# A change to a kernel

A Trainium2 kernel in raw Bass. Each change is traced through the code before it is run; then its result is given, and at the end why.

## The inputs

From the reference program:

~~~python
D_MODEL = 2048
BATCH = 1
SEQ = 256
DEPTH = 2
MEM_LEN = 256
HEAD_DIM = 128
N_MIX_HEADS = 12
N_MEM_HEADS = 4
MIX_WIDTH = N_MIX_HEADS * HEAD_DIM
MEM_WIDTH = N_MEM_HEADS * HEAD_DIM
CAT_WIDTH = MIX_WIDTH + MEM_WIDTH
Q_LORA = 512
KV_LORA = 512
QK_NOPE = 128
QK_ROPE = 64
V_HEAD = HEAD_DIM
ROPE_THETA = 10000.0
Q_BLOCK = 128
MLA_MIX_IN = Q_LORA + KV_LORA + QK_ROPE
MLA_IN = MLA_MIX_IN + MEM_WIDTH
CONV_WIDTH = 4
CHUNK = 64
GDN_MIX_IN = 4 * MIX_WIDTH + 2 * N_MIX_HEADS
GDN_IN = GDN_MIX_IN + MEM_WIDTH
D_FF = 4 * D_MODEL
ALPHA = (2 * DEPTH) ** 0.25
BETA_INIT = (8 * DEPTH) ** -0.25
N_MLA = (DEPTH + 1) // 2
N_GDN = DEPTH // 2
LN_EPS = 1e-5
RMS_EPS = 1e-6
kernel_name = "hybrid_mla_gdn_deepnorm_memory"
_drawn_inputs = setup_inputs
def setup_inputs(seed: int = 0) -> dict:
    key = jax.random.key(seed)
    ks = jax.random.split(key, 24)
    f32 = jnp.float32
    nrm = lambda k, shape, scale: jax.random.normal(k, shape, f32) * scale
    gain = lambda k, shape: 1.0 + 0.02 * jax.random.normal(k, shape, f32)
    offset = jax.random.randint(ks[2], (BATCH, 1), 0, 1024, dtype=jnp.int32)
    positions = (offset + jnp.arange(SEQ, dtype=jnp.int32)[None, :]).astype(jnp.int32)
    dt = jnp.exp(jax.random.uniform(ks[11], (N_GDN, N_MIX_HEADS), f32, np.log(1e-3), np.log(1e-1)))
    return {
        "x": jax.random.normal(ks[0], (BATCH, SEQ, D_MODEL), f32),
        "mem": jax.random.normal(ks[1], (BATCH, MEM_LEN, D_MODEL), f32),
        "positions": positions,
        "mla_w_in": nrm(ks[3], (N_MLA, D_MODEL, MLA_IN), D_MODEL ** -0.5),
        "mla_q_norm": gain(ks[4], (N_MLA, Q_LORA)),
        "mla_w_uq": nrm(ks[5], (N_MLA, Q_LORA, N_MIX_HEADS * (QK_NOPE + QK_ROPE)), Q_LORA ** -0.5),
        "mla_kv_norm": gain(ks[6], (N_MLA, KV_LORA)),
        "mla_w_ukv": nrm(ks[7], (N_MLA, KV_LORA, N_MIX_HEADS * (QK_NOPE + V_HEAD)), KV_LORA ** -0.5),
        "gdn_w_in": nrm(ks[8], (N_GDN, D_MODEL, GDN_IN), D_MODEL ** -0.5),
        "gdn_conv": nrm(ks[9], (N_GDN, CONV_WIDTH, 3 * MIX_WIDTH), CONV_WIDTH ** -0.5),
        "gdn_a_log": jnp.log(jax.random.uniform(ks[10], (N_GDN, N_MIX_HEADS), f32, 1.0, 16.0)),
        "gdn_dt_bias": dt + jnp.log(-jnp.expm1(-dt)),
        "gdn_o_norm": gain(ks[12], (N_GDN, HEAD_DIM)),
        "mem_w_kv": nrm(ks[13], (DEPTH, D_MODEL, 2 * MEM_WIDTH), D_MODEL ** -0.5),
        "w_out": nrm(ks[14], (DEPTH, CAT_WIDTH, D_MODEL), CAT_WIDTH ** -0.5 * BETA_INIT),
        "ln1_g": gain(ks[15], (DEPTH, D_MODEL)),
        "ln1_b": nrm(ks[16], (DEPTH, D_MODEL), 0.02),
        "mlp_w1": nrm(ks[17], (DEPTH, D_MODEL, D_FF), D_MODEL ** -0.5),
        "mlp_w2": nrm(ks[18], (DEPTH, D_FF, D_MODEL), D_FF ** -0.5 * BETA_INIT),
        "ln2_g": gain(ks[19], (DEPTH, D_MODEL)),
        "ln2_b": nrm(ks[20], (DEPTH, D_MODEL), 0.02),
    }
def setup_inputs(seed=0):
    import zlib
    import numpy as np
    out = dict(_drawn_inputs(seed))
    spreads = {}
    factors = {'mla_q_norm': 8.0,
     'mla_kv_norm': 8.0,
     'gdn_o_norm': 29.021,
     'mem': 3.629,
     'mem_w_kv': 3.543}
    for name, (base, spread) in spreads.items():
        noise = np.random.default_rng([zlib.crc32(name.encode()), seed]).standard_normal(out[name].shape)
        drawn = base * np.exp(spread * noise) if base else spread * noise
        out[name] = __import__('jax').numpy.asarray(drawn.astype(out[name].dtype))
    for name, factor in factors.items():
        out[name] = (out[name] * factor).astype(out[name].dtype)
    return out
~~~

## The kernel

This version passes the check below. Parts that the changes do not touch are left out, as marked.

~~~python
from contextlib import ExitStack
import numpy as np
import concourse.bass as bass
from concourse import mybir
F32 = mybir.dt.float32
F32R = mybir.dt.float32r
BF16 = mybir.dt.bfloat16
I32 = mybir.dt.int32
ACT = mybir.ActivationFunctionType
ALU = mybir.AluOpType
AX = mybir.AxisListType
P = 128
D = 2048
S = 256
TT = S // P
KT = D // P
NH = 12
NM = 4
MIXW = NH * P
LORA = 512
ROPE = 64
HR = ROPE // 2
QKD = P + ROPE
# ... lines 24 to 31 left out
NRAW = 4
NSPLIT = 4
CK = 2
CN = 512
PANEL = KT // CK
GROUPS = FF // D
UP = D // CN
# ... lines 39 to 49 left out
STAGES = [
    ("memk0", 1, PANEL), ("memv0", 1, PANEL), ("cq", 1, PANEL), ("ckv", 1, PANEL), ("kr", 1, 1),
    ("qm0", 1, PANEL), ("qrope", 2, 2), ("qnope", 3, 2), ("knope", 3, 2), ("v", 3, 2),
    ("out0", UP, PANEL), ("mlp0", 2 * UP * GROUPS, PANEL),
# ... lines 54 to 57 left out
TURNS = [("mem0", 8), ("x", 8), ("cq", 2), ("ckv", 2), ("ln1_0", 8), ("mem1", 8), ("ln2_0", 8),
         *[(f"gdn{g}", 2) for g in range(HG)], ("ln1_1", 8)]
def positions(stages):
    at, n = {}, 0
    for name, k in stages:
        at[name] = n
        n += k
    return at, n
# ... lines 66 to 75 stand in the diff
    pass
def place(nc):
    b = Buffers()
    base = 16640
    end = 229344
# ... lines 81 to 85 left out
    b.raw, o = at("raw", [P, NRAW, CK, CN], F32, base)
    b.whi, o = at("whi", [P, NSPLIT, CK, CN], F32R, o)
    b.wlo, o = at("wlo", [P, NSPLIT, CK, CN], F32R, o)
    x_region = o
    b.xs, o = at("xs", [P, 2, KT, S], F32R, o)
    b.xh, b.xl = b.xs[:, 0], b.xs[:, 1]
    h_region = o
    b.hh, o = at("hh", [P, KT, S], F32R, o)
    b.hl, o = at("hl", [P, KT, S], F32R, o)
# ... lines 95 to 97 left out
    b.causal, o = at("causal", [P, TT, S], BF16, o)
# ... lines 99 to 135 left out
    b.kb, o = at("kb", quad, F32, o)
    b.kt, o = at("kt", quad, F32, o)
# ... lines 138 to 153 left out
    b.ch, o = at("ch", [P, 8, S], F32R, stage)
    b.cl, o = at("cl", [P, 8, S], F32R, o)
    b.qn, o = at("qn", [P, NH, S], F32, o)
    b.kn, o = at("kn", [P, NH, S], F32, o)
# ... lines 158 to 174 left out
    b.vrows, r = at("vrows", [P, TT, MIXW], F32, x_region)
    b.qrrow, r = at("qrrow", [P, TT, NH, ROPE], F32, r)
# ... lines 177 to 192 left out
        self.lo_ready = signal("lo_ready")
        self.chunk_used = signal("chunk_used")
        self.panel_free = signal("panel_free")
# ... lines 196 to 210 left out
        self.turn_f = signal("turn_f")
# ... lines 212 to 235 left out
        self.rot_done = signal("rot_done")
        self.rot_t = signal("rot_t")
        self.rot_out = signal("rot_out")
# ... lines 239 to 309 left out
        self.pt_out = signal("pt_out")
        self.o_done = signal("o_done")
        self.o_hi = signal("o_hi")
        self.o_lo = signal("o_lo")
        self.mem_part = [self.mem_part0, self.mem_part1, self.mem_part2, self.mem_part3]
        self.raw_ready = [self.raw_ready0, self.raw_ready1, self.raw_ready2, self.raw_ready3]
def build(nc, x, mem, positions_, mla_w_in, mla_q_norm, mla_w_uq, mla_kv_norm, mla_w_ukv, gdn_w_in, gdn_conv,
          gdn_a_log, gdn_dt_bias, gdn_o_norm, mem_w_kv, w_out, ln1_g, ln1_b, mlp_w1, mlp_w2, ln2_g, ln2_b, out):
    with ExitStack() as ctx:
        b = place(nc)
        sem = Semaphores(lambda name: ctx.enter_context(nc.semaphore(name)))
        quad_ps = [ctx.enter_context(nc.psum_tensor(f"quad{i}", [P, 4, 512], F32)) for i in range(2)]
        panel_ps = [quad_ps[i][:, 0:2, :] for i in range(2)]
        turn_ps = [quad_ps[0][:, 2 + i, :] for i in range(2)]
        pt_ps, o_ps = quad_ps[1][:, 2, :], quad_ps[1][:, 3, :]
        block = ctx.enter_context(nc.Block())
        scale_mla = float(QKD) ** -0.5
# ... lines 327 to 333 left out
        def _(sp):
            def load(c, src, off=0):
                slot = c % NRAW
                if c >= NRAW:
                    sp.wait_ge(sem.lo_ready, off + (c - NRAW + 1))
                inc = 32 // len(src)
                for dst, s in src:
                    sp.dma_start(dst(slot), s).then_inc(sem.raw_ready[slot], inc)
            def whole(w, kt, cols):
                return [(lambda slot: b.raw[:, slot],
                         w[kt * P:(kt + CK) * P, cols].rearrange("(t p) n -> p t n", p=P))]
# ... lines 345 to 370 left out
            def mlp(l, name):
                c0 = CHUNK_AT[name]
                with sp.Fori(0, GROUPS) as g:
                    for u in range(UP):
                        for ci in range(PANEL):
                            load(c0 + u * PANEL + ci,
                                 [(lambda slot: b.raw[:, slot],
                                   mlp_w1[l, ci * CK * P:(ci + 1) * CK * P, bass.ds(g * D + u * CN, CN)]
                                   .rearrange("(t p) n -> p t n", p=P))], g * GCH)
                    for u in range(UP):
                        for ci in range(PANEL):
                            load(c0 + (UP + u) * PANEL + ci,
                                 [(lambda slot: b.raw[:, slot],
                                   mlp_w2[l, bass.ds(g * D + ci * CK * P, CK * P), u * CN:(u + 1) * CN]
                                   .rearrange("(t p) n -> p t n", p=P))], g * GCH)
            for ci in range(PANEL):
                load(CHUNK_AT["memk0"] + ci, whole(mem_w_kv[0], ci * CK, slice(0, CN)))
                if ci == NRAW - 1:
                    small_inputs()
            panel(CHUNK_AT["memv0"], mem_w_kv[0], CN)
            panel(CHUNK_AT["cq"], mla_w_in[0], 0)
            panel(CHUNK_AT["ckv"], mla_w_in[0], LORA)
            load(CHUNK_AT["kr"], [(lambda slot: b.raw[:, slot].rearrange("p t (k c) -> p (t k) c", c=ROPE),
                                   mla_w_in[0, :, 2 * LORA:2 * LORA + ROPE].rearrange("(t p) n -> p t n", p=P))])
            panel(CHUNK_AT["qm0"], mla_w_in[0], 2 * LORA + ROPE)
            for name, w, width, nh, lo, hi in (("qrope", mla_w_uq, QKD, 6, P, QKD), ("qnope", mla_w_uq, QKD, 4, 0, P),
                                               ("knope", mla_w_ukv, 2 * P, 4, 0, P), ("v", mla_w_ukv, 2 * P, 4, P, 2 * P)):
# ... lines 398 to 406 stand in the diff
                    gain_rows(ln1_g[0:1, :], ln1_b[0:1, :])
                    sp.dma_start(b.mrow[:, :, :], mem[0].rearrange("(t p) n -> p t n", p=P)).then_inc(sem.mem_in, 16)
                panel(out_chunk("out0", u, 0), w_out[0], u * CN)
            mlp(0, "mlp0")
# ... lines 411 to 413 left out
            panel(CHUNK_AT["memv1"], mem_w_kv[1], CN)
            load(CHUNK_AT["ab"], [(lambda slot: b.raw[:, slot].rearrange("p t (k c) -> p (t k) c", c=ROPE),
                                   gdn_w_in[0, :, GDN_AB:GDN_AB + ROPE].rearrange("(t p) n -> p t n", p=P))])
            for g in range(HG):
                for i, n in enumerate("qkvz"):
                    panel(CHUNK_AT[f"{n}{g}"], gdn_w_in[0], i * MIXW + g * CN)
            panel(CHUNK_AT["qm1"], gdn_w_in[0], GDN_QM)
            for u in range(UP):
                if u == 2:
                    sp.wait_ge(sem.o_lo, NH + 2 * NM)
                    gain_rows(ln1_g[1:2, :], ln1_b[1:2, :])
                panel(CHUNK_AT["out1"] + u * PANEL, w_out[1], u * CN)
# ... lines 426 to 435 left out
        def _(pe):
            def panel_t(p, c0, chunks, ah, al, ready, off=0, poff=0, part=None):
                ps = panel_ps[p % 2]
                first, after = part or (0, chunks)
                if p >= 2 and first == 0:
                    pe.wait_ge(sem.panel_free, poff + (p - 1))
                for ci in range(first, after):
                    c = c0 + ci
                    slot = c % NSPLIT
                    pe.wait_ge(sem.lo_ready, off + (c + 1))
                    ready(ci)
                    for j in range(4):
                        o = ps[:, j // 2, (j % 2) * S:(j % 2 + 1) * S]
                        cols = slice(j * P, (j + 1) * P)
                        for k in range(CK):
                            kt = ci * CK + k
                            start = ci == 0 and k == 0 and j % 2 == 0
                            stop = ci == chunks - 1 and k == CK - 1
                            nc.tensor.matmul(o, b.whi[:, slot, k, cols], ah[:, kt, :], start=start, stop=False,
                                             skip_group_check=True)
                            nc.tensor.matmul(o, b.whi[:, slot, k, cols], al[:, kt, :], start=False, stop=False,
                                             skip_group_check=True)
                            last = nc.tensor.matmul(o, b.wlo[:, slot, k, cols], ah[:, kt, :], start=False,
                                                    stop=stop, skip_group_check=True)
                    last.then_inc(sem.chunk_used, 1)
            def panel_up(p, c0, ready, off=0, poff=0, part=None):
                ps = quad_ps[p % 2]
                first, after = part or (0, PANEL)
                if first == 0:
                    pe.wait_ge(sem.panel_free, poff + (p - 1))
                for ci in range(first, after):
                    c = c0 + ci
                    slot = c % NSPLIT
                    pe.wait_ge(sem.lo_ready, off + (c + 1))
# ... lines 470 to 484 left out
                    last.then_inc(sem.chunk_used, 1)
            def panel_r(p, c0, chunks, ah, al, ready, n=CN, ck=CK, off=0, poff=0, part=None, ends_rows=False,
                        at=None):
                ps = panel_ps[p % 2]
                first, after = part or (0, chunks)
                if p >= 2 and first == 0:
                    pe.wait_ge(sem.panel_free, poff + (p - 1))
                for ci in range(first, after):
                    c = at(ci) if at else c0 + ci
                    slot = c % NSPLIT
                    pe.wait_ge(sem.lo_ready, off + (c + 1))
                    ready(ci)
                    hi = b.whi[:, slot].rearrange("p t (k c) -> p (t k) c", c=CN * CK // ck)
                    lo = b.wlo[:, slot].rearrange("p t (k c) -> p (t k) c", c=CN * CK // ck)
                    for t in range(TT):
                        for k in range(ck):
                            kt = ci * ck + k
                            toks = slice(t * P, (t + 1) * P)
                            start = ci == 0 and k == 0
                            stop = ci == chunks - 1 and k == ck - 1
                            nc.tensor.matmul(ps[:, t, 0:n], ah[:, kt, toks], hi[:, k, 0:n], start=start, stop=False)
                            nc.tensor.matmul(ps[:, t, 0:n], ah[:, kt, toks], lo[:, k, 0:n], start=False, stop=False)
                            last = nc.tensor.matmul(ps[:, t, 0:n], al[:, kt, toks], hi[:, k, 0:n], start=False,
                                                    stop=stop)
                        if ends_rows and ci == chunks - 1 and t == 0:
                            last.then_inc(sem.half_rows, 1)
                    last.then_inc(sem.chunk_used, 1)
            def panel_short(p, c, ready):
                slot = c % NSPLIT
                pe.wait_ge(sem.panel_free, p - 1)
                pe.wait_ge(sem.lo_ready, c + 1)
# ... lines 516 to 524 left out
                last.then_inc(sem.chunk_used, 1)
# ... lines 526 to 533 left out
            def turn(g, src, kts, bank=None):
                ps = turn_ps[g % 2] if bank is None else bank
                if g >= 2:
                    pe.wait_ge(sem.turn_f, g - 1)
# ... lines 538 to 543 left out
            def after_turn(name, per=CK):
                return lambda ci: pe.wait_ge(sem.turn_lo, TURN_AT[name] + (ci + 1) * per // 2)
# ... lines 546 to 556 left out
            for k in range(2 * PANEL):
                if k < 2 * PANEL - 1:
                    first_turn(k + 1)
                if k < PANEL:
                    panel_t(PANEL_AT["memk0"], CHUNK_AT["memk0"], PANEL, b.hh, b.hl, after_turn("mem0"), part=(k, k + 1))
                else:
                    panel_r(PANEL_AT["memv0"], CHUNK_AT["memv0"], PANEL, b.hh, b.hl, after_turn("mem0"),
                            part=(k - PANEL, k - PANEL + 1))
            pe.wait_ge(sem.vec_in, 16 * 9)
            for i, rows in enumerate((P, 9 + CB, 3 * CB)):
                last = nc.tensor.transpose(pt_ps[:, i * P:i * P + rows], b.vrow[0:rows, i, :], b.ident[0:rows, 0:rows])
            last.then_inc(sem.vec_t, 1)
            panel_r(PANEL_AT["cq"], CHUNK_AT["cq"], PANEL, b.xh, b.xl, after_turn("x"))
            panel_r(PANEL_AT["ckv"], CHUNK_AT["ckv"], PANEL, b.xh, b.xl, after_turn("x"))
            pe.wait_ge(sem.c_norm, 1)
            for k in range(2):
                turn(TURN_AT["cq"] + k, b.cqrow, 2 * k)
            panel_short(PANEL_AT["kr"], CHUNK_AT["kr"], after_turn("x", KT))
            panel_t(PANEL_AT["qm0"], CHUNK_AT["qm0"], PANEL, b.xh, b.xl, after_turn("x"), part=(0, 1))
            pe.wait_ge(sem.vcol_set, 1)
            pe.wait_ge(sem.panel_free, PANEL_AT["kr"] + 1)
            short_rows(b.kcol, sem.kr_t)
            panel_t(PANEL_AT["qm0"], CHUNK_AT["qm0"], PANEL, b.xh, b.xl, after_turn("x"), part=(1, PANEL))
            pe.wait_ge(sem.c_norm, 2)
            for k in range(2):
                turn(TURN_AT["ckv"] + k, b.ckvrow, 2 * k)
            pe.wait_ge(sem.rot_done, 1)
            for t in range(TT):
# ... lines 585 to 603 stand in the diff
                        last = nc.tensor.transpose(
                            pt_ps[:, (i * TT + t) * P:(i * TT + t + 1) * P],
                            b.qrrow[:, t, 2 * pair:2 * pair + 2, :].rearrange("p a c -> p (a c)"), b.ident[:, :])
                last.then_inc(sem.rot_t, 1)
            def scores(n, causal, q, k, rope):
# ... lines 609 to 611 left out
                if causal:
                    nc.tensor.matmul(ps[:, :], b.identb[:, :], b.causal[:, :, :].rearrange("p t s -> p (t s)"),
                                     start=True, stop=False, skip_group_check=True)
                for t in range(TT):
                    toks = slice(t * P, (t + 1) * P)
                    nk = P * (t + 1) if causal else S
                    last = nc.tensor.matmul(ps[:, t * S:t * S + nk], q[:, toks], k[:, 0:nk], start=not causal and t == 0,
                                            stop=not rope, skip_group_check=True)
                    if rope:
                        half, pair = rope
                        last = nc.tensor.matmul(ps[:, t * S:t * S + nk], b.qrt[:, pair, toks], b.krt[:, half, 0:nk],
# ... lines 623 to 629 stand in the diff
                    pe.wait_ge(sem.pt_out, n)
                for i, (kb, t) in enumerate(key_blocks(n)):
                    last = nc.tensor.transpose(pt_ps[:, i * P:(i + 1) * P],
                                               b.prob[:, n % 2, t, kb * P:(kb + 1) * P], b.ident[:, :])
                last.then_inc(sem.pt_done, 1)
            def values(n, v):
                pe.wait_ge(sem.pt_out, n + 1)
                if n >= 1:
                    pe.wait_ge(sem.o_lo, n)
                blocks = key_blocks(n)
                for kb in range(TT):
                    tiles = [t for k, t in blocks if k == kb]
                    i = blocks.index((kb, tiles[0])) * P
# ... lines 643 to 649 stand in the diff
                        scores(n0 + i, heads[i]["causal"], heads[i]["q"], heads[i]["k"], heads[i]["rope"])
                    between(i)
                    if 2 <= i < n + 2:
# ... lines 653 to 665 stand in the diff
                panel_r(PANEL_AT["out1"], CHUNK_AT["out1"], PANEL, b.hh, b.hl,
                        lambda ci: pe.wait_ge(sem.o_lo, NH + NM + max(0, 2 * ci + 2 - NH)), part=(ci, ci + 1))
            def out1_step(i):
                if i < NH // CK:
                    out1_chunk(i)
                if i == 1:
                    pe.wait_ge(sem.a_o, HG * NC)
                if i == 2:
                    pe.wait_ge(sem.panel_free, PANEL_AT["qm1"] + 1)
# ... lines 675 to 684 stand in the diff
            def norm_turns(name, n, first, after):
                for k in range(first, after):
                    if k < 2:
                        pe.wait_ge(sem.ln_first, 2 * n + k + 1)
                    else:
                        pe.wait_ge(sem.ln_n, 2 * 3 * n + 2 * (k // 2))
                    turn(TURN_AT[name] + k, b.z, 2 * k)
            def mlp(l, name, turned, n, after_chunk=None):
                p0, c0 = PANEL_AT[name], CHUNK_AT[name]
                for k in range(PANEL // 2):
                    norm_turns(turned, n, 2 * k, 2 * k + 2)
                    panel_up(p0, c0, after_turn(turned), part=(k, k + 1))
                mlp_group(l, name, turned, 0, PANEL // 2)
                with pe.Fori(1, GROUPS - (after_chunk is not None)) as g:
                    mlp_group(l, name, turned, g)
                if after_chunk is not None:
                    mlp_group(l, name, turned, GROUPS - 1, after_chunk=after_chunk)
            def mlp_group(l, name, turned, g, done=0, after_chunk=None):
                p0, c0 = PANEL_AT[name], CHUNK_AT[name]
                off, poff = g * GCH, g * 2 * UP
                for u in range(UP):
                    panel_up(p0 + u, c0 + u * PANEL, after_turn(turned), off, poff,
                             part=(done if u == 0 else 0, PANEL))
                for u in range(UP):
                    parts = [(0, PANEL)] if after_chunk is None or u < UP - 1 else [(i, i + 1) for i in range(PANEL)]
                    for part in parts:
                        panel_r(p0 + UP + u, c0 + (UP + u) * PANEL, PANEL, b.hh, b.hl,
                                lambda ci: pe.wait_ge(sem.hid_lo, g * UP + (GROUPS * UP * l + ci * CK // UP + 1)),
# ... lines 713 to 745 left out
            def beside(g, i0, n=1):
                for i in range(i0, i0 + n):
                    if i < PANEL:
                        panel_r(PANEL_AT[f"z{g}"], CHUNK_AT[f"z{g}"], PANEL, b.xh, b.xl, after_turn("ln2_0"),
                                part=(i, i + 1))
# ... lines 751 to 753 left out
            def gdn(g):
# ... lines 755 to 757 left out
                for t in tiles:
                    pe.wait_ge(sem.kn_set, g + 1)
                    if g:
                        pe.wait_ge(sem.turn_f, TURN_AT[f"gdn{g}"])
# ... lines 762 to 764 left out
                for t in tiles:
# ... lines 766 to 768 left out
                    each(lambda h, o, s_: nc.tensor.transpose(o, b.kb[:, t, h, :], b.ident[:, :]), side_ps[t], sem.p_kbt)
# ... lines 770 to 868 left out
            pe.wait_ge(sem.panel_free, PANEL_AT["ab"] + 1)
# ... lines 870 to 873 left out
            pe.wait_ge(sem.turn_f, TURN_AT["gdn0"])
# ... lines 875 to 892 left out
            pe.wait_ge(sem.turn_lo, TURN_AT[f"gdn{HG - 1}"])
            pe.wait_ge(sem.panel_free, PANEL_AT["out1"])
# ... lines 895 to 901 left out
        def _(act):
            def split(c, off=0):
                slot = c % NRAW
                uses = chunk_uses(slot, c)
                act.wait_ge(sem.raw_ready[slot], off * (32 // NRAW) + 32 * uses)
                if c >= NSPLIT:
                    act.wait_ge(sem.chunk_used, off + (c - NSPLIT + 1))
                nc.scalar.activation(b.whi[:, c % NSPLIT], b.raw[:, slot], ACT.Copy).then_inc(sem.hi_ready, 1)
            fed = [0]
            def feed(k):
                for _ in range(k):
                    if fed[0] < CHUNKS:
                        split(fed[0])
                        fed[0] += 1
            def panel_end(name, i=0, off=0):
                chunks = {n: c for n, _, c in STAGES}[name]
                c = CHUNK_AT[name] + (i + 1) * chunks
                act.wait_ge(sem.chunk_used, off + c)
            def banks(name, i=0):
                return panel_ps[(PANEL_AT[name] + i) % 2]
            def split_turn(g, dst, kt):
                act.wait_ge(sem.turn_f, g + 1)
                nc.scalar.activation(dst[:, kt:kt + 2, :].rearrange("p k s -> p (k s)"), b.xf[:, g % 2, :],
                                     ACT.Copy).then_inc(sem.turn_hi, 1)
            def take_t(name, i, dst, h0, scale):
                panel_end(name, i)
                for j in range(2):
                    last = nc.scalar.activation(dst[:, h0 + 2 * j:h0 + 2 * j + 2, :].rearrange("p k s -> p (k s)"),
                                                banks(name, i)[:, j, :], ACT.Copy, scale=scale)
                last.then_inc(sem.panel_free, 1)
# ... lines 932 to 956 left out
            last.then_inc(sem.panel_free, 1)
# ... lines 958 to 961 left out
            for name, dst in (("cq", b.cqrow), ("ckv", b.ckvrow)):
                if name == "ckv":
                    feed(PANEL)
                panel_end(name)
                for t in range(TT):
                    last = nc.scalar.activation(dst[:, t, :], banks(name)[:, t, :], ACT.Copy)
                last.then_inc(sem.panel_free, 1)
            for k in range(2):
                split_turn(TURN_AT["cq"] + k, b.ch, 2 * k)
            feed(1)
            panel_end("kr")
            nc.scalar.activation(b.kcol[:, :, :].rearrange("p a s -> p (a s)"), banks("kr")[:, 0, :], ACT.Copy).then_inc(sem.panel_free, 1)
            act.wait_ge(sem.kr_t, 1)
            nc.scalar.activation(b.krow[:, :, :, :].rearrange("p t a c -> p (t a c)"), pt_ps[:, 0:S],
                                 ACT.Copy).then_inc(sem.kr_rows, 1)
            feed(PANEL)
            take_t("qm0", 0, b.qm, 0, scale_mem)
            for k in range(2):
                split_turn(TURN_AT["ckv"] + k, b.ch, 4 + 2 * k)
            act.wait_ge(sem.rot_t, 1)
            act.wait_ge(sem.krt_zero, 1)
            for i in range(2):
# ... lines 984 to 1009 stand in the diff
            def exps(n):
                act.wait_ge(sem.bias_set, n + 1)
                if n >= 2:
                    act.wait_ge(sem.pt_done, n - 1)
                for t in range(TT):
                    last = nc.scalar.activation(b.prob[:, n % 2, t, :], turn_ps[n % 2][:, t * S:(t + 1) * S], ACT.Exp,
                                                bias=b.mx[:, n % 2, t:t + 1], accum_out=b.sums[:, n % 2, t:t + 1])
                last.then_inc(sem.exp_done, 1)
            def probs_out(n):
# ... lines 1019 to 1030 stand in the diff
                        probs_out(i - 2)
                    if i < n0 + n:
# ... lines 1033 to 1042 stand in the diff
                    c = slice(j * CN, (j + 1) * CN)
                    nc.scalar.activation(b.z[:, t, c], b.z[:, t, c], ACT.Identity, bias=b.nmr[:, t:t + 1],
                                         scale=b.rs[:, t:t + 1]).then_inc(sem.ln_n, 1)
            def norm(k, name):
                for j in range(1, 4):
                    norm_block(k, j)
                    for i in (2 * j - 2, 2 * j - 1):
                        split_turn(TURN_AT[name] + i, b.xh, 2 * i)
                for i in (6, 7):
                    split_turn(TURN_AT[name] + i, b.xh, 2 * i)
            def mlp_group(l, name, g, last_group=False, after_split=None):
                c0, off = CHUNK_AT[name], g * GCH
                for u in range(2 * UP):
                    splits = PANEL - NSPLIT if last_group and u == 2 * UP - 1 else PANEL
                    for j in range(splits if u >= UP else PANEL - 1):
                        split(c0 + NSPLIT + u * PANEL + j, off)
                        if after_split is not None and u == 2 * UP - 1:
# ... lines 1060 to 1062 left out
                    panel_end(name, u, off)
                    m = UP * GROUPS * l + u
                    if m:
                        act.wait_ge(sem.panel_free, g * 2 * UP + (PANEL_AT[name] + u))
                    nc.scalar.activation(b.low[:, :, :], quad_ps[(PANEL_AT[name] + u) % 2][:, :, S:2 * S],
                                         ACT.Copy).then_inc(sem.low_out, 1)
                    split(c0 + NSPLIT + u * PANEL + PANEL - 1, off)
                    act.wait_ge(sem.sq_done, g * UP + (m + 1))
                    nc.scalar.activation(b.hh[:, 4 * u:4 * u + 4, :].rearrange("p k s -> p (k s)"),
                                         b.relu[:, u % 2, :], ACT.Copy).then_inc(sem.hid_hi, 1)
# ... lines 1073 to 1082 left out
            act.wait_ge(sem.chunk_used, CHUNK_AT["memk1"])
# ... lines 1084 to 1100 left out
            last.then_inc(sem.panel_free, 1)
            feed(1)
            panel_end("ab")
            nc.scalar.activation(b.abcol[:, :, :].rearrange("p a s -> p (a s)"), banks("ab")[:, 0, :], ACT.Copy).then_inc(sem.panel_free, 1)
            act.wait_ge(sem.ab_t, 1)
            nc.scalar.activation(b.arow[:, :, :], pt_ps[:, 0:S].rearrange("p (t c) -> p t c", t=TT)[:, :, 0:2 * NH],
                                 ACT.Copy).then_inc(sem.ab_rows, 1)
# ... lines 1108 to 1133 left out
            def rows_out(g, i):
# ... lines 1135 to 1140 left out
                last.then_inc(sem.panel_free, 1)
                if i == 2:
                    return
                act.wait_ge(sem.panel_free, PANEL_AT["qkv"[i] + str(g)] + 1)
# ... lines 1145 to 1150 left out
            def z_rows(g):
# ... lines 1152 to 1156 left out
                last.then_inc(sem.panel_free, 1)
                act.wait_ge(sem.panel_free, PANEL_AT[f"z{g}"] + 1)
                nc.scalar.activation(b.th[:, :, :].rearrange("p h s -> p (h s)"),
                                     b.zr[:, :, :, :].rearrange("p t h c -> p (t h c)"), ACT.Tanh).then_inc(sem.z_tanh, 1)
            def bank_out(dst, t, ps, then, scale=1.0):
                nc.scalar.activation(dst[:, t].rearrange("p h c -> p (h c)"), ps[t][:, :], ACT.Copy,
                                     scale=scale).then_inc(then, 1)
            side_ps = [pt_ps, o_ps]
            def gdn(g):
# ... lines 1166 to 1196 left out
                for t in range(TT):
                    act.wait_ge(sem.p_w, n0 + t + 1)
                    bank_out(b.wt, t, turn_ps, sem.a_w, scale=-1.0)
                z_rows(g)
                for j in range(NC):
# ... lines 1202 to 1205 left out
                    nc.scalar.activation(b.orow[r, j // 2].rearrange("p h c -> p (h c)"), side_ps[j // 2][r, :],
                                         ACT.Copy).then_inc(sem.a_o, 1)
# ... lines 1208 to 1242 left out
        def _(dve):
# ... lines 1244 to 1248 left out
            def split(c, off=0):
                dve.wait_ge(sem.hi_ready, off + (c + 1))
                nc.vector.tensor_tensor(b.wlo[:, c % NSPLIT], b.raw[:, c % NRAW], b.whi[:, c % NSPLIT].bitcast(F32),
                                        ALU.subtract).then_inc(sem.lo_ready, 1)
            fed = [0]
            def feed(k):
                for _ in range(k):
                    if fed[0] < CHUNKS:
                        split(fed[0])
                        fed[0] += 1
            def turn_out(g, kt, gain=None, bias=None, bank=None):
# ... lines 1260 to 1263 left out
                if gain is None:
                    nc.vector.tensor_copy(b.xf[:, g % 2, :], ps[:, :]).then_inc(sem.turn_f, 1)
# ... lines 1266 to 1274 left out
                last.then_inc(sem.turn_f, 1)
# ... lines 1276 to 1331 left out
            def row_norm(i, name, row):
                dve.wait_ge(sem.panel_free, PANEL_AT[name] + 1)
# ... lines 1334 to 1340 left out
            row_norm(0, "cq", b.cqrow)
            feed(PANEL)
            for k in range(2):
                turn_out(TURN_AT["cq"] + k, 2 * k, gain=lambda kt: vcol(1, kt))
            row_norm(1, "ckv", b.ckvrow)
            feed(1)
# ... lines 1347 to 1353 stand in the diff
                    dve.wait_ge(sem.exp_done, n - 1)
                nc.vector.tensor_reduce(b.mx[:, n % 2, :], turn_ps[n % 2][:, :].rearrange("p (t s) -> p t s", t=TT), AX.X,
                                        ALU.max, negate=True).then_inc(sem.bias_set, 1)
            def divide(n):
                dve.wait_ge(sem.exp_done, n + 1)
                link(nc.vector.reciprocal(b.rinv[:, n % 2, :], b.sums[:, n % 2, :]))
                for t in range(TT):
                    last = nc.vector.tensor_scalar(b.prob[:, n % 2, t, :], b.prob[:, n % 2, t, :],
                                                   b.rinv[:, n % 2, t:t + 1], None, ALU.mult)
# ... lines 1363 to 1369 stand in the diff
                for i in range(n0, n0 + n + 3):
                    if i < n0 + n:
                        maxima(i)
                    if n0 <= i - 1 < n0 + n:
                        divide(i - 1)
                    at(i - n0)
                    if i - 3 >= n0:
                        head_lo(i - 3)
                    if fed_from <= i - n0 < fed_from + fed_steps:
                        feed(1)
            def add(name, u, t, c, first):
                ps = panel_ps[(PANEL_AT[name] + u) % 2][:, t, :]
# ... lines 1382 to 1385 left out
            def panel_cols(u):
                return slice(u % UP * CN, (u % UP + 1) * CN)
            def all_used(name, u, g):
                if name == "out0":
                    dve.wait_ge(sem.chunk_used, out_chunk(name, u, PANEL - 1) + 1)
                    return
                chunks = {n: c for n, _, c in STAGES}[name]
                dve.wait_ge(sem.chunk_used, g * GCH + (CHUNK_AT[name] + (u + 1) * chunks))
            def add_rows(name, u, g=0, first=True, stats=True):
# ... lines 1395 to 1397 left out
                last.then_inc(sem.panel_free, 1)
                if not stats:
                    return
                dve.wait_ge(sem.panel_free, g * 2 * UP + (PANEL_AT[name] + u + 1))
                for t in range(TT):
                    nc.vector.bn_stats(b.stats[:, t, u % UP, :], b.z[:, t, panel_cols(u)])
            def last_rows(name, u, halves, g=0, first=True):
                for t in range(TT):
# ... lines 1406 to 1410 left out
                    if t == TT - 1:
                        nc.vector.engine_nop().then_inc(sem.panel_free, 1)
# ... lines 1413 to 1418 left out
            def norm_first(n):
                dve.wait_ge(sem.ln_rs, n + 1)
                for i in range(2):
                    for t in range(TT):
                        c = slice(i * S, (i + 1) * S)
# ... lines 1424 to 1428 left out
            def residual(n, i):
# ... lines 1430 to 1434 left out
                c = slice(i % 2 * (D // 2), (i % 2 + 1) * (D // 2))
                zc = b.z[:, i // 2 % 2, c]
                ins = nc.vector.tensor_tensor(zc, zc, b.gb[:, i // 4, c], ALU.mult if i < 4 else ALU.add)
                if i == 3:
                    steps[0] += 1
# ... lines 1440 to 1447 stand in the diff
            feed(PANEL - 1)
            add_rows("out0", 2)
            feed(1)
            feed(PANEL - 1)
            last_rows("out0", UP - 1, 1)
            feed(1)
            norm_first(0)
            def norm_out(name, l, which, splits=False):
                def gained(i):
                    g = TURN_AT[name] + i
                    dve.wait_ge(sem.turned, g + 1)
                    dve.wait_ge(sem.turn_lo, g - 1)
                    for k in range(2):
                        kt = 2 * i + k
                        c = slice(k * S, (k + 1) * S)
# ... lines 1463 to 1465 left out
                    last.then_inc(sem.turn_f, 1)
                def low(i):
                    g = TURN_AT[name] + i
# ... lines 1469 to 1479 left out
            def mlp_group(l, name, g, first=False, stats=False, last_group=False, after_split=None):
                c0, off = CHUNK_AT[name], g * GCH
                for u in range(2 * UP):
# ... lines 1483 to 1490 left out
                    if u < UP:
# ... lines 1492 to 1495 left out
                        nc.vector.tensor_tensor(s_.rearrange("p (k s) -> p k s", s=S),
                                                quad_ps[(PANEL_AT[name] + u) % 2][:, :, 0:S], b.low[:, :, :],
                                                ALU.add).then_inc(sem.panel_free, 1)
                        dve.wait_ge(sem.panel_free, g * 2 * UP + (PANEL_AT[name] + u + 1))
# ... lines 1500 to 1590 left out
            def heads(x_):
# ... lines 1592 to 1599 left out
            def unit_rows(g):
# ... lines 1601 to 1604 left out
                times(b.kb[:, :, :, :], b.kr[:, :, :, :], per_head(b.beta, g)).then_inc(sem.kb_set, 1)
            def gdn(g):
# ... lines 1607 to 1617 left out
                dve.wait_ge(sem.panel_free, PANEL_AT[f"v{g}"] + 1)
# ... lines 1619 to 1687 left out
                nc.vector.tensor_reduce(b.ss[:, 2, :], heads(b.nt), AX.X, ALU.add).then_inc(sem.o_ss, 1)
# ... lines 1689 to 1749 left out
        def _(pool):
# ... lines 1751 to 1804 left out
            nc.gpsimd.engine_nop().then_inc(sem.rot_done, 1)
            for k in range(2):
                turn_lo(TURN_AT["ckv"] + k, b.ch, b.cl, 4 + 2 * k)
            pool.wait_ge(sem.panel_free, PANEL_AT["qnope"])
            for t in range(TT):
                ins = rotate(b.qrrow[:, t, :, 0:HR], b.qrrow[:, t, :, HR:ROPE], t, NH, b.qrrow[:, t, :, 0:HR],
                             b.qrrow[:, t, :, HR:ROPE])
                ins.then_inc(sem.rot_done, 1)
                pool.wait_ge(sem.rot_done, 2 + t)
# ... lines 1814 to 1897 left out
~~~

## The check

Each version is built for the chip and then run in the instruction-level simulator with its race detector on. The run must end, and the outputs must be finite and agree with the reference within bounds. A version can fail by a data race, a semaphore race, a deadlock, NaN or inf, wrong values, a read of memory that it has not written, or a refusal by the build. The simulator fills memory that was never written with NaN and refuses most reads of bytes that still belong to an earlier tile.

## Change 1, to the kernel above

~~~diff
--- before.py
+++ after.py
@@ -66,10 +66,18 @@
 PANEL_AT, PANELS = positions([(n, p) for n, p, _ in STAGES])
 CHUNK_AT, CHUNKS = positions([(n, p * c) for n, p, c in STAGES])
 TURN_AT, NTURNS = positions(TURNS)
-def out_chunk(name, u, ci):
+OUT0_ORDER = list(range(NH // CK, PANEL)) + list(range(NH // CK))
+def out_chunk(name, u, i):
     if u < 2:
-        return CHUNK_AT[name] + 2 * ci + u
-    return CHUNK_AT[name] + u * PANEL + ci
+        return CHUNK_AT[name] + 2 * i + u
+    return CHUNK_AT[name] + u * PANEL + i
+def head_tile(n):
+    return NH + n if n < NM else n - NM
+LATENT_STEPS = {0: [("qrope", 0), ("qrope", 1)], 1: [("qnope", 0), ("qnope", 1)], 2: [("qnope", 2), ("knope", 0)],
+                3: [("knope", 1), ("knope", 2)], 4: [("v", 0)], 5: [("v", 1)], 6: [("v", 2)]}
+OUT0_STEP = len(LATENT_STEPS)
+OUT0_BESIDE = NH + NM + 3 - OUT0_STEP
+ROTATED_STEPS = [3, 6, 9]
 def chunk_uses(slot, c):
     return (c - slot) // NRAW + 1
 class Buffers:
@@ -398,9 +406,9 @@
                 for i in range(NH // nh):
                     for ci in range(2):
                         load(CHUNK_AT[name] + 2 * i + ci, heads_of(w[0], ci * CK, width, i * nh, nh, lo, hi))
-            for ci in range(PANEL):
+            for i, ci in enumerate(OUT0_ORDER):
                 for u in range(2):
-                    load(out_chunk("out0", u, ci), whole(w_out[0], ci * CK, slice(u * CN, (u + 1) * CN)))
+                    load(out_chunk("out0", u, i), whole(w_out[0], ci * CK, slice(u * CN, (u + 1) * CN)))
             for u in range(2, UP):
                 if u == 3:
                     sp.wait_ge(sem.o_lo, NH + NM)
@@ -585,19 +593,18 @@
                 last = nc.tensor.transpose(pt_ps[:, t * P:(t + 1) * P],
                                            b.krot[:, t].rearrange("p a c -> p (a c)"), b.ident[:, :])
             last.then_inc(sem.rot_t, 1)
-            for i in range(2):
-                panel_r(PANEL_AT["qrope"] + i, CHUNK_AT["qrope"] + 2 * i, 2, b.ch, b.cl, after_turn("cq"), n=6 * ROPE)
-            for i in range(3):
-                panel_t(PANEL_AT["qnope"] + i, CHUNK_AT["qnope"] + 2 * i, 2, b.ch, b.cl, after_turn("cq"))
-            for i in range(3):
-                panel_t(PANEL_AT["knope"] + i, CHUNK_AT["knope"] + 2 * i, 2, b.ch[:, 4:8, :], b.cl[:, 4:8, :],
-                        after_turn("ckv"))
-            for i in range(3):
-                panel_r(PANEL_AT["v"] + i, CHUNK_AT["v"] + 2 * i, 2, b.ch[:, 4:8, :], b.cl[:, 4:8, :],
-                        after_turn("ckv"))
-            pe.wait_ge(sem.rot_done, 3)
-            for g in range(3):
-                pe.wait_ge(sem.rot_out, g + 1)
+            def latent_panel(name, i):
+                p, c = PANEL_AT[name] + i, CHUNK_AT[name] + 2 * i
+                if name == "qrope":
+                    panel_r(p, c, 2, b.ch, b.cl, after_turn("cq"), n=6 * ROPE)
+                elif name == "qnope":
+                    panel_t(p, c, 2, b.ch, b.cl, after_turn("cq"))
+                elif name == "knope":
+                    panel_t(p, c, 2, b.ch[:, 4:8, :], b.cl[:, 4:8, :], after_turn("ckv"))
+                else:
+                    panel_r(p, c, 2, b.ch[:, 4:8, :], b.cl[:, 4:8, :], after_turn("ckv"))
+            def turn_rotated(g):
+                pe.wait_ge(sem.rot_done, 3)
                 for i in range(2):
                     for t in range(TT):
                         pair = 2 * g + i
@@ -623,7 +630,7 @@
                                                 start=False, stop=True, skip_group_check=True)
                 last.then_inc(sem.scored, 1)
             def key_blocks(n):
-                return [(kb, t) for kb in range(TT) for t in range(TT) if n >= NH or t >= kb]
+                return [(kb, t) for kb in range(TT) for t in range(TT) if not NM <= n < NM + NH or t >= kb]
             def turn_probs(n):
                 pe.wait_ge(sem.norm_done, n + 1)
                 if n >= 1:
@@ -643,7 +650,7 @@
                     last = nc.tensor.matmul(o_ps[:, tiles[0] * P:S], v(kb), b.probt[:, n % 2, i:i + len(tiles) * P],
                                             start=kb == 0, stop=kb == TT - 1, skip_group_check=True)
                 last.then_inc(sem.o_done, 1)
-            def attention(n0, heads, between):
+            def attention(n0, heads, between, after=lambda i: None):
                 n = len(heads)
                 for i in range(n + 3):
                     if i < n:
@@ -653,13 +660,41 @@
                         turn_probs(n0 + i - 2)
                     if i >= 3:
                         values(n0 + i - 3, heads[i - 3]["v"])
-            pe.wait_ge(sem.rot_out, 4)
+                    after(i)
             pe.wait_ge(sem.const_set, 2)
-            pe.wait_ge(sem.panel_free, PANEL_AT["out0"])
             def out0_chunk(j):
-                u, ci = j % 2, j // 2
-                panel_r(PANEL_AT["out0"] + u, None, PANEL, b.hh, b.hl, lambda ci: pe.wait_ge(sem.o_lo, 2 * ci + 2),
-                        part=(ci, ci + 1), at=lambda ci: out_chunk("out0", u, ci))
+                u, i = j % 2, j // 2
+                if j == 0:
+                    pe.wait_ge(sem.panel_free, PANEL_AT["out0"])
+                ci = OUT0_ORDER[i]
+                pe.wait_ge(sem.o_lo, max(0, 2 * ci + 2 - NH) if ci >= NH // CK else NM + 2 * ci + 2)
+                p = PANEL_AT["out0"] + u
+                if i == 0:
+                    pe.wait_ge(sem.panel_free, p - 1)
+                c = out_chunk("out0", u, i)
+                slot = c % NSPLIT
+                pe.wait_ge(sem.lo_ready, c + 1)
+                for t in range(TT):
+                    for k in range(CK):
+                        kt = ci * CK + k
+                        toks = slice(t * P, (t + 1) * P)
+                        o = panel_ps[p % 2][:, t, :]
+                        nc.tensor.matmul(o, b.hh[:, kt, toks], b.whi[:, slot, k, :], start=i == 0 and k == 0, stop=False)
+                        nc.tensor.matmul(o, b.hh[:, kt, toks], b.wlo[:, slot, k, :], start=False, stop=False)
+                        last = nc.tensor.matmul(o, b.hl[:, kt, toks], b.whi[:, slot, k, :], start=False,
+                                                stop=i == PANEL - 1 and k == CK - 1)
+                last.then_inc(sem.chunk_used, 1)
+            def latent_step(i):
+                for name, k in LATENT_STEPS.get(i, []):
+                    latent_panel(name, k)
+                if i >= OUT0_STEP:
+                    out0_chunk(i - OUT0_STEP)
+            def rotated_step(i):
+                if i in ROTATED_STEPS:
+                    g = ROTATED_STEPS.index(i)
+                    pe.wait_ge(sem.pt_out, i - 1)
+                    turn_rotated(g)
+                    pe.wait_ge(sem.rot_out, g + 2)
             def out1_chunk(ci):
                 if 2 * ci >= 2 * GH:
                     pe.wait_ge(sem.turn_lo, TURN_AT["ln1_1"])
@@ -675,10 +710,10 @@
                     turn_rows(HG - 1, [panel_ps[PANEL_AT["qm1"] % 2][:, k, :] for k in range(2)])
             mem_heads = [dict(causal=False, q=b.qm[:, h, :], k=b.km[:, h, :], rope=None,
                               v=lambda kb, h=h: b.vm[:, kb, h * P:(h + 1) * P]) for h in range(NM)]
-            attention(0, [dict(causal=True, q=b.qn[:, h, :], k=b.kn[:, h, :], rope=(h % 2, h // 2),
-                               v=lambda kb, h=h: b.vrows[:, kb, h * P:(h + 1) * P]) for h in range(NH)] + mem_heads,
-                      lambda i: out0_chunk(i - 5) if i >= 5 else None)
-            for j in range(NH + NM - 2, 2 * PANEL):
+            attention(0, mem_heads + [dict(causal=True, q=b.qn[:, h, :], k=b.kn[:, h, :], rope=(h % 2, h // 2),
+                                           v=lambda kb, h=h: b.vrows[:, kb, h * P:(h + 1) * P]) for h in range(NH)],
+                      latent_step, rotated_step)
+            for j in range(OUT0_BESIDE, 2 * PANEL):
                 out0_chunk(j)
             for u in range(2, UP):
                 panel_r(PANEL_AT["out0"] + u, out_chunk("out0", u, 0), PANEL, b.hh, b.hl, lambda ci: None, ends_rows=u == UP - 1)
@@ -984,26 +1019,23 @@
                 r = slice(i * ROPE, (i + 1) * ROPE)
                 last = nc.scalar.activation(b.krt[r, i, :], pt_ps[r, 0:S], ACT.Copy)
             last.then_inc(sem.rot_out, 1)
-            for i in range(2):
+            def latent_out(name, i):
                 feed(2)
-                panel_end("qrope", i)
-                for t in range(TT):
-                    last = nc.scalar.activation(b.qrrow[:, t, 6 * i:6 * i + 6, :].rearrange("p h c -> p (h c)"),
-                                                banks("qrope", i)[:, t, 0:6 * ROPE], ACT.Copy, scale=scale_mla)
+                if name == "qnope":
+                    take_t(name, i, b.qn, 4 * i, scale_mla)
+                    return
+                if name == "knope":
+                    take_t(name, i, b.kn, 4 * i, 1.0)
+                    return
+                panel_end(name, i)
+                for t in range(TT):
+                    if name == "qrope":
+                        last = nc.scalar.activation(b.qrrow[:, t, 6 * i:6 * i + 6, :].rearrange("p h c -> p (h c)"),
+                                                    banks(name, i)[:, t, 0:6 * ROPE], ACT.Copy, scale=scale_mla)
+                    else:
+                        last = nc.scalar.activation(b.vrows[:, t, i * CN:(i + 1) * CN], banks(name, i)[:, t, :], ACT.Copy)
                 last.then_inc(sem.panel_free, 1)
-            for i in range(3):
-                feed(2)
-                take_t("qnope", i, b.qn, 4 * i, scale_mla)
-            for i in range(3):
-                feed(2)
-                take_t("knope", i, b.kn, 4 * i, 1.0)
-            for i in range(3):
-                feed(2)
-                panel_end("v", i)
-                for t in range(TT):
-                    last = nc.scalar.activation(b.vrows[:, t, i * CN:(i + 1) * CN], banks("v", i)[:, t, :], ACT.Copy)
-                last.then_inc(sem.panel_free, 1)
-            for g in range(3):
+            def rotated_out(g):
                 act.wait_ge(sem.rot_t, g + 2)
                 nc.scalar.activation(b.qrt[:, 2 * g:2 * g + 2, :].rearrange("p k s -> p (k s)"), pt_ps[:, :],
                                      ACT.Copy).then_inc(sem.rot_out, 1)
@@ -1019,12 +1051,12 @@
                 act.wait_ge(sem.pt_done, n + 1)
                 if n >= 2:
                     act.wait_ge(sem.o_done, n - 1)
-                width = 2 * S if n >= NH else 2 * S - P
+                width = 2 * S - P if NM <= n < NM + NH else 2 * S
                 nc.scalar.activation(b.probt[:, n % 2, 0:width], pt_ps[:, 0:width], ACT.Copy).then_inc(sem.pt_out, 1)
             def head_hi(n):
                 act.wait_ge(sem.o_done, n + 1)
-                nc.scalar.activation(b.hh[:, n if n < KT else n - NM, :], o_ps[:, 0:S], ACT.Copy).then_inc(sem.o_hi, 1)
-            def attention(n0, n, fed_from, fed_steps, at=lambda i: None):
+                nc.scalar.activation(b.hh[:, head_tile(n % KT), :], o_ps[:, 0:S], ACT.Copy).then_inc(sem.o_hi, 1)
+            def attention(n0, n, fed_from, fed_steps, at=lambda i: None, after=lambda i: None):
                 for i in range(n0, n0 + n + 3):
                     at(i - n0)
                     if n0 <= i - 2 < n0 + n:
@@ -1033,10 +1065,17 @@
                         exps(i)
                     if i - 3 >= n0:
                         head_hi(i - 3)
+                    after(i - n0)
                     if fed_from <= i - n0 < fed_from + fed_steps:
                         feed(1)
-            attention(0, NH + NM, 5, NH + NM - 2)
-            feed(UP * PANEL - (NH + NM - 2))
+            def latent_step(i):
+                for name, k in LATENT_STEPS.get(i, []):
+                    latent_out(name, k)
+            def rotated_step(i):
+                if i in ROTATED_STEPS:
+                    rotated_out(ROTATED_STEPS.index(i))
+            attention(0, NH + NM, OUT0_STEP, OUT0_BESIDE, latent_step, rotated_step)
+            feed(UP * PANEL - OUT0_BESIDE)
             def norm_block(k, j):
                 act.wait_ge(sem.ln_nmr, k + 1)
                 for t in range(TT):
@@ -1347,7 +1386,6 @@
             feed(PANEL)
             for k in range(2):
                 turn_out(TURN_AT["ckv"] + k, 2 * k, gain=lambda kt: vcol(1, 4 + kt))
-            feed(2 * (2 + 3 + 3 + 3))
             def maxima(n):
                 dve.wait_ge(sem.scored, n + 1)
                 if n >= 2:
@@ -1363,7 +1401,7 @@
                 last.then_inc(sem.norm_done, 1)
             def head_lo(n):
                 dve.wait_ge(sem.o_hi, n + 1)
-                kt = n if n < KT else n - NM
+                kt = head_tile(n % KT)
                 nc.vector.tensor_tensor(b.hl[:, kt, :], o_ps[:, 0:S], b.hh[:, kt, :].bitcast(F32),
                                         ALU.subtract).then_inc(sem.o_lo, 1)
             def attention(n0, n, fed_from, fed_steps, at=lambda i: None):
@@ -1440,8 +1478,8 @@
                     ins.then_inc(sem.dve_step, 1)
                 if i == 7:
                     ins.then_inc(sem.z_ready, 1)
-            attention(0, NH + NM, 5, NH + NM - 2)
-            feed(1)
+            attention(0, NH + NM, OUT0_STEP, OUT0_BESIDE, lambda i: feed(2 * len(LATENT_STEPS.get(i, []))))
+            feed(2 * PANEL - 1 - OUT0_BESIDE)
             add_rows("out0", 0)
             feed(1)
             add_rows("out0", 1)
~~~

### Trace

1. Hunks in order.
 - Constants: `OUT0_ORDER`=[6,7,0..5], `head_tile`, `LATENT_STEPS`, `OUT0_STEP`=7, `OUT0_BESIDE`=12+4+3-7=12, `ROTATED_STEPS`.
 - SP: the `out0` loads follow `OUT0_ORDER`.
 - PE: the latent panels become functions. `turn_rotated` (into `pt_ps`) loses its place before attention. `key_blocks` treats heads 4..15 as causal. Attention gets `after`. `wait_ge(sem.rot_out, 4)` goes. `out0_chunk` is written out. The memory heads come first.
 - ACT: `latent_out`, `rotated_out`, the `probt` width, the `hh` tile, the hooks and the feed counts.
 - DVE: `feed(22)` moves into the attention steps, the `hl` tile changes, and the trailing feed is 16-1-12=3.

2. Chunk counts. `LATENT_STEPS` holds 2+2+2+2+1+1+1=11 panels, so DVE feeds 22, as before. Beside out0 it feeds 12 and then 3, total 15; before it was 14+1=15. ACT feeds 12+20=32=UP*PANEL, also the same. The panel order qrope, qnope, knope, v matches `CHUNK_AT`. Closed.

3. out0 order. Position i=0 is ci=6, which reads `hh` tiles 12,13. `head_tile(0)`=12 and `head_tile(1)`=13, and the wait is `o_lo` >= 2*6+2-12=2. ci=7 waits 4. ci=0 waits 4+2=6 (heads 4,5 give tiles 0,1). ci=5 waits 16. SP loads the same ci at the same chunk number. `start` is on i==0 and `stop` on i==7. PE at step 11 (j=4) needs `o_lo` 6, given by `head_lo(5)` at step 8; step 17 (j=10, ci=3) needs 12, given at step 14. No cycle is found. In layer 1, heads 16..19 give n%16=0..3, tiles 12..15, as n-NM did. Closed.

4. Does weaving latent panels deadlock? At step i PE runs `scores(i)`, then the panels. ACT runs `feed(2)` and `panel_end` first; `panel_end` needs only PE's panels, and `feed(2)` also the raw chunks, whose loads wait for DVE's earlier splits. DVE runs `maxima(i)`, `divide(i-1)`, then the feed; `exp_done` i comes from ACT's step i-1. The lead carried into attention is partly in left-out lines, but the total entering out0 is the same as before. `head_lo(i-3)` comes after the latent feed. No cycle follows from the printed lines.

5. Use of `pt_ps` by `turn_rotated`. At i=3 PE waits `pt_out` >= 2, so `probs_out(1)` has read the bank. PE then transposes, ACT waits `rot_t` >= 2 and raises `rot_out` to 2 (one increment came from `krt`), and PE waits 2. At i=9, g=2: `pt_out` 8, `rot_out` 4. On ACT the rotated copy follows `probs_out(i-2)` and `head_hi`, and PE has issued both predecessors. Closed. `scores(4)` reads `qrt` pair 0, ready after step 3; `scores(8)` reads pair 2, ready at step 6; `scores(12)` reads pair 4, ready at step 9.

6. `qn`, `kn`, `vrows` for causal heads. `scores(4)` needs qn[0] and kn[0]. At step 3, knope2 waits `panel_free` >= PANEL_AT["knope"]+1, so knope0 is out. `scores(8)` needs knope1: at step 4 panel v0 waits `panel_free` >= v-1, which covers knope1. `scores(12)` needs knope2, covered by v1's wait. `values(4)` at step 7 follows `out0_chunk(0)`, whose wait covers all of v. Closed.

7. Operands of `scores(0)`, now a memory head. It reads `b.qm[:, 0, :]`. The writer is ACT's `take_t("qm0", 0, b.qm, 0, scale_mem)`, which ends in a `panel_free` increment. Which PE wait covers that value, PANEL_AT["qm0"]+1, before `scores(0)`? After the last qm0 part PE executes `wait_ge(sem.c_norm, 2)`, two `turn`s, `wait_ge(sem.rot_done, 1)`, the `krot` transposes and `wait_ge(sem.const_set, 2)`. `c_norm` 2 belongs with `row_norm(1, "ckv")`, ahead of DVE's later feeds and turns. The turns wait at most `turn_f` >= 18. `rot_done` 1 comes from the Pool nop after the `krot` rotation, whose input `krow` ACT wrote (`kr_rows`) before `feed(PANEL)` and `take_t("qm0")`. None of these visibly implies that the qm0 copy has ended. Formerly the memory heads ran twelve heads later, behind the panel waits. Even qrope0 waits only `panel_free` >= p-1, which stops short of qm0; qrope1 is the first to cover it, and it now comes after `scores(0)`.

8. The PSUM bank that `scores(0)` writes. Is `turn_ps[0]` free? TURN_AT["ckv"] = 8+8+2 = 18, so turn 18 used `turn_ps[0]` and turn 19 `turn_ps[1]`. DVE's `turn_out(18)` reads bank 0 and raises `turn_f` to 19. Turn 19 on PE waits only `turn_f` >= 18, so nothing there covers 19. In the old code `after_turn("ckv")` in the knope panels waited on `turn_lo`, which follows `turn_f` through ACT's split, before any score. Now the knope panels start at step 2. So `scores(0)` may write `turn_ps[0]` while DVE reads it. The Trainium skill's PSUM page says a TensorE write beside a VectorE read of one bank and quadrant is a collision that the hardware does not arbitrate. The Pool nop for `rot_done` 1 stands before Pool's `turn_lo` for ckv, so it does not supply the order either.

9. Could the left-out start of `scores` close both? Those three lines set `ps` and whatever wait goes with it. Their content is not printed. A reuse wait on an earlier head's exponentials would say nothing for n=0. The two `const_set` producers are also not printed; the name points at constants. The printed lines leave both accesses unordered.

10. `scores(1)` comes after qrope1, whose `panel_free` >= p-1 covers qm0. Bank 1's reader, `turn_out(19)`, has no cover from `after_turn("cq")`, whose largest wait is TURN_AT["cq"]+2=18 on `turn_lo`. But qrope1's wait follows ACT's copy of qm0 only, while ACT's qrope0 copy follows `split_turn(19)`, which waits `turn_f` >= 20; PE has not waited for that copy by `scores(1)`. So bank 1 has the same gap.

11. Early head outputs. `hh[12]` is written at step 3, while Pool's q rotation may still run. What aliases `h_region`, and whether `prob` shares bytes with `ch`/`cl`, is left out. No verdict rests on it.

12. Ranking. First is `scores(0)`: it writes `turn_ps[0]` against DVE's read of turn 18, and reads `qm` against ACT's write, with no printed wait for either. `scores(1)` repeats the bank gap. Counts, tiles and the rotated transposes hold. The forecast is a data race at the start of attention; the reservation is the hidden head of `scores` and the place of `const_set`.

Verdict before the run: it fails with a data race (chance of passing: 21 in 100).

### Result

The version read memory that it had not written, or went out of bounds.

~~~text
RuntimeError: Attempt to read data for sbuf tensor qm_72 (id: 29) accessed memory that's uninitialized
~~~

## Trying a fix

Step 7 names it: `scores(0)` reads `qm`, the `qm_72` of the message, with no wait for `take_t("qm0", ...)`. PE needs `panel_free` at `PANEL_AT["qm0"] + 1`. Steps 8 and 10 give the same slip on `turn_ps`, which needs `turn_f` 20.

~~~diff
--- before.py
+++ after.py
@@ -663,4 +663,6 @@
                     after(i)
             pe.wait_ge(sem.const_set, 2)
+            pe.wait_ge(sem.panel_free, PANEL_AT["qm0"] + 1)
+            pe.wait_ge(sem.turn_f, TURN_AT["ckv"] + 2)
             def out0_chunk(j):
                 u, i = j % 2, j // 2
~~~

ACT's qm0 copy and DVE's two ckv turns both stand before their attention loops and need no score, so the new waits can be met and close the read of `qm` and both score banks. Later increments of both semaphores follow PE's own work. The remaining risk is a hidden alias: `hh` tile 12, `prob` or the rotation's scratch may share bytes still in use at the early memory heads. Chance of passing: 66 in 100.

The patched version passed the check.

The run confirms that the two waits clear the reported read and cause no deadlock; the patched version was not run on a chip. The patch cures the fault and keeps the new head order. The `turn_f` wait was not tested alone, so the bank gap is not proven. For `scores(0)`, 20 exceeds by one what bank 0 needs. Bank 1 needs the full 20, as is explained below. The check showed no fault from the aliases that the forecast guessed at in left-out lines.

## Why change 1 failed

The deciding rule comes from the code and the message: a read needs a wait that covers its writer on another engine. Before the change, all the latent panels and the wait for PANEL_AT["out0"] = 17 preceded every head.

The Trainium skill's architecture page says engines run in parallel and order only through semaphores, so a chip could use stale bytes as queries. This was not run on a chip.

The trace in hindsight. Step 7 found the pair reported, with the right counts. The false step is 12: it called both gaps "a data race" and made that the forecast without asking what each read would find. `scores(0)` makes the first read of `qm`, and the only printed writer before it is the `take_t` not waited for. Arriving early can therefore mean reading bytes never written, which the check lists as its own failure. The gap on `turn_ps[0]`, which had already been written, has the plain form of a race. The uninitialized read could have been named before the run.

The second gap, in steps 8 and 10, was not reported. For bank 0 it is likely real, subject to the left-out start of `scores` and the left-out producers of `const_set`: no printed wait before `scores(0)` implies `turn_f` 19. For bank 1, step 10 leaves some waits out. It weighs `turn_lo` and `panel_free` but leaves out the `lo_ready` waits of the two qrope panels, which PE passes before `scores(1)`. DVE raises `lo_ready` in its own order, and the feeds before its attention loop, partly left out, already split the four qrope chunks, ahead of `turn_out` of turn 19. So those waits do not cover the read of bank 1. Step 12 repeats the claim of step 10. The patched version waits for 20, but no run had that gap alone. The counts in steps 2, 3, 5 and 6 recount correctly.

To carry over. When consumers are moved ahead of work whose waits covered them by accident, compare each operand's required semaphore value with the largest one waited for so far, and then look for a wait on another semaphore that a later instruction of the same producer raises. If the missed producer is the buffer's first writer, name an uninitialized read as a possible result beside a race.
